# A change to a kernel

A Trainium2 kernel in Tile. Each change is traced through the code before it is run; then its result is given, and at the end why.

## The inputs

From the reference program:

~~~python
D_MODEL = 1024
BATCH = 1
SEQ = 4096
DEPTH = 1
A_DK = 128
A_DV = 128
A_HEADS = D_MODEL // (2 * A_DV)
CONV_K = 4
B_DK = 128
B_DV = 128
B_HEADS = D_MODEL // (2 * B_DV)
ROPE_BASE = 10000.0
CHUNK = 64
N_GROUPS = 8
EXPERTS_PER_GROUP = 8
N_EXPERTS = N_GROUPS * EXPERTS_PER_GROUP
TOP_K = 2
D_EXPERT = 256
EPS = 1e-6
A_QK = A_HEADS * A_DK
A_V = A_HEADS * A_DV
A_CONV = 2 * A_QK + A_V
B_QK = B_HEADS * B_DK
B_V = B_HEADS * B_DV
D_MIX = A_V + B_V
IN_SIZES = (A_QK, A_QK, A_V, A_V, A_HEADS, A_HEADS, B_QK, B_QK, B_V, B_V)
D_IN = sum(IN_SIZES)
kernel_name = "hybrid_deltanet_retention_hmoe"
_drawn_inputs = setup_inputs
def setup_inputs(seed: int = 0) -> dict:
    key = jax.random.key(seed)
    ks = jax.random.split(key, 20)
    f32 = jnp.float32
    def nrm(k, shape, scale):
        return jax.random.normal(k, shape, f32) * scale
    def gain(k, shape):
        return 1.0 + 0.02 * jax.random.normal(k, shape, f32)
    x = nrm(ks[0], (BATCH, SEQ, D_MODEL), 1.0)
    attn_norm = gain(ks[1], (DEPTH, D_MODEL))
    w_in = nrm(ks[2], (DEPTH, D_MODEL, D_IN), D_MODEL ** -0.5)
    conv_a = nrm(ks[3], (DEPTH, CONV_K, A_CONV), CONV_K ** -0.5)
    a_log = jnp.log(jax.random.uniform(ks[4], (DEPTH, A_HEADS), f32, 1.0, 16.0))
    dt = jnp.exp(jax.random.uniform(ks[5], (DEPTH, A_HEADS), f32, math.log(1e-3), math.log(1e-1)))
    dt_bias = dt + jnp.log(-jnp.expm1(-dt))
    norm_a = gain(ks[6], (DEPTH, A_DV))
    norm_b = gain(ks[7], (DEPTH, B_V))
    w_out = nrm(ks[8], (DEPTH, D_MIX, D_MODEL), D_MIX ** -0.5)
    ffn_norm = gain(ks[9], (DEPTH, D_MODEL))
    w_router_group = nrm(ks[10], (DEPTH, D_MODEL, N_GROUPS), D_MODEL ** -0.5)
    w_router_expert = nrm(ks[11], (DEPTH, D_MODEL, N_EXPERTS), D_MODEL ** -0.5)
    w_gate = nrm(ks[12], (DEPTH, N_EXPERTS, D_MODEL, D_EXPERT), D_MODEL ** -0.5)
    w_up = nrm(ks[13], (DEPTH, N_EXPERTS, D_MODEL, D_EXPERT), D_MODEL ** -0.5)
    w_down = nrm(ks[14], (DEPTH, N_EXPERTS, D_EXPERT, D_MODEL), D_EXPERT ** -0.5)
    final_norm = gain(ks[15], (D_MODEL,))
    return {"x": x, "attn_norm": attn_norm, "w_in": w_in, "conv_a": conv_a,
            "a_log": a_log, "dt_bias": dt_bias, "norm_a": norm_a, "norm_b": norm_b,
            "w_out": w_out, "ffn_norm": ffn_norm, "w_router_group": w_router_group,
            "w_router_expert": w_router_expert, "w_gate": w_gate, "w_up": w_up,
            "w_down": w_down, "final_norm": final_norm}
def setup_inputs(seed=0):
    import zlib
    import numpy as np
    out = dict(_drawn_inputs(seed))
    spreads = {}
    factors = {'norm_a': 14.963, 'norm_b': 15.061, 'final_norm': 8.196, 'ffn_norm': 5.98}
    for name, (base, spread) in spreads.items():
        noise = np.random.default_rng([zlib.crc32(name.encode()), seed]).standard_normal(out[name].shape)
        drawn = base * np.exp(spread * noise) if base else spread * noise
        out[name] = jnp.asarray(drawn.astype(out[name].dtype))
    for name, factor in factors.items():
        out[name] = (out[name] * factor).astype(out[name].dtype)
    return out
~~~

## The kernel

This version passes the check below. Parts that the changes do not touch are left out, as marked.

~~~python
import math
from contextlib import ExitStack
import numpy as np
import concourse.bass as bass
import concourse.tile as tile
from concourse import mybir
F32 = mybir.dt.float32
F32R = mybir.dt.float32r
BF = mybir.dt.bfloat16
I32 = mybir.dt.int32
AF = mybir.ActivationFunctionType
OP = mybir.AluOpType
PSUM = bass.MemoryType.PSUM
DRAM = bass.MemoryType.DRAM
P = 128
D = 1024
KC = D // P
T = 512
NT = T // P
EPS = 1e-6
# ... lines 21 to 24 left out
NEXP, NGRP, EPG, DE = 64, 8, 8, 256
LEVELS = (1, 2, 4, 8, 16, 32, 64)
C_ID, C_UT, C_ONE, C_NEG = 0, 128, 256, 384
# ... lines 28 to 31 left out
C_N = C_CB + 512
def constants(S):
    i = np.arange(P)
    J, I = np.meshgrid(i, i, indexing="ij")
# ... lines 36 to 54 left out
def rows(ap, off, pat):
    return bass.AP(tensor=ap.tensor, offset=ap.offset + off, ap=pat)
def mixer(tc, x, attn_norm, w_in, conv_a, a_log, dt_bias, norm_a, norm_b, cst, rope, mixed):
    nc = tc.nc
    S = x.shape[-2]
    DIN = w_in.shape[-1]
    with ExitStack() as ctx:
        cp = ctx.enter_context(tc.tile_pool(name="c", bufs=1))
        wp = ctx.enter_context(tc.tile_pool(name="w", bufs=2))
        xp = ctx.enter_context(tc.tile_pool(name="x", bufs=2))
        hp = ctx.enter_context(tc.tile_pool(name="h", bufs=1))
        gp = ctx.enter_context(tc.tile_pool(name="g", bufs=2))
        sp = ctx.enter_context(tc.tile_pool(name="s", bufs=2))
        pacc = ctx.enter_context(tc.tile_pool(name="pa", bufs=2, space=PSUM))
        ptr = ctx.enter_context(tc.tile_pool(name="pt", bufs=2, space=PSUM))
        psm = ctx.enter_context(tc.tile_pool(name="ps", bufs=4, space=PSUM))
        C = cp.tile([P, C_N], F32, name="cst")
        nc.sync.dma_start(C, cst)
        ident = C[:, C_ID:C_ID + P]
# ... lines 74 to 80 left out
        pp = ptr.tile([P, 512], F32, name="tr")
# ... lines 82 to 93 left out
        ex = cp.tile([P, 16], F32, name="ex")
# ... lines 95 to 102 left out
        hh = hp.tile([P, KC, T], F32R, name="hh")
        hl = hp.tile([P, KC, T], F32R, name="hl")
        def load_w(c0, n):
            wh = wp.tile([P, KC, 264], F32R, name="wh")
            wl = wp.tile([P, KC, 264], F32R, name="wl")
            for k in range(KC):
                if k % 4 == 0:
                    raw = wp.tile([P, 4, 264], F32, name="wraw")
                    nc.sync.dma_start(raw[:, :, :n], rows(w_in, c0 + k * P * DIN, [[DIN, P], [P * DIN, 4], [1, n]]))
                sc = pcol[:, 48 + k:49 + k]
# ... lines 113 to 118 left out
            a = pacc.tile([P, T], F32, name="acc")
# ... lines 120 to 127 left out
            a = pacc.tile([P, T], F32, name="acc")
# ... lines 129 to 134 left out
        def silu_gate(a, nrm, n):
            th = gp.tile([P, 256], F32, name="th", bufs=1)
# ... lines 137 to 141 left out
        def norm_out(po, e, gs, t0, col):
            ss = sp.tile([P, 2], F32, name="ss", bufs=4)
            jk = sp.tile([P, P], BF, name="jk", bufs=2)
# ... lines 145 to 165 left out
                    tr = ptr.tile([P, 4, P], F32, name="tr")
# ... lines 167 to 242 left out
def gdn_pair(tc, sb, pr, co, gs, qkv, vt, L):
    nc = tc.nc
    sp, gp, ptr, psm, ex, Sa = L["sp"], L["gp"], L["ptr"], L["psm"], L["ex"], L["Sa"]
    ident, neg, C, norm_out = L["ident"], L["neg"], L["C"], L["norm_out"]
    BETA, GC, NEGC, EGC, DEC, ELAST = range(6)
    t0 = sb * T
    col = lambda w, c, h: co[:, w, 4 * c + h:4 * c + h + 1]
# ... lines 250 to 254 left out
    jk = sp.tile([P, P], BF, name="jk", bufs=2)
    for i, h in enumerate(hs):
        tr = ptr.tile([P, NT, P], F32, name="tr")
# ... lines 258 to 262 left out
        tr = ptr.tile([P, NT, P], F32, name="tr")
# ... lines 264 to 276 left out
    at, qd, am = [], [], []
    for i, h in enumerate(hs):
        tr = ptr.tile([P, NT, P], F32, name="tr")
# ... lines 280 to 283 left out
        tr = ptr.tile([P, NT, P], F32, name="tr")
# ... lines 285 to 293 left out
        a_ = gp.tile([P, NT, P], F32, name="at")
# ... lines 295 to 308 left out
    X, U = [None, None], [None, None]
    idb = ident[:, None, :].to_broadcast([P, NT, P])
    for li, m in enumerate(LEVELS):
# ... lines 312 to 317 left out
        for i in range(2):
# ... lines 319 to 321 left out
                tr = ptr.tile([P, NT, P], F32, name="tr")
                for c in range(NT):
                    nc.tensor.transpose(tr[:, c], u[:, c], ident)
                xx = gp.tile([P, NT, P], F32, name="X")
# ... lines 326 to 331 left out
            ws = gp.tile([P, NT, P], F32, name="ws")
# ... lines 333 to 342 left out
    for c in range(NT):
# ... lines 344 to 361 left out
        for i, h in enumerate(hs):
            nc.tensor.matmul(pS[:, i], kd[:, i, c], y[:, i], start=True, stop=True)
        for i, h in enumerate(hs):
            nc.vector.scalar_tensor_tensor(Sa[:, h], Sa[:, h], col(ELAST, c, h), pS[:, i], op0=OP.mult, op1=OP.add)
        norm_out(po, tk[:, EQ, c::4], gs[c], t0 + c * P, 256 * pr)
def ret_pair(tc, sb, pr, L):
    nc = tc.nc
    sp, gp, ptr, psm, Sb = L["sp"], L["gp"], L["ptr"], L["psm"], L["Sb"]
    ident, utri, C, norm_out = L["ident"], L["utri"], L["C"], L["norm_out"]
    load_w, proj_n, silu_gate, rope, nrow = L["load_w"], L["proj_n"], L["silu_gate"], L["rope"], L["nrow"]
    t0 = sb * T
    hs = (2 * pr, 2 * pr + 1)
    rt = gp.tile([P, NT, 192], F32, name="rt")
    nc.sync.dma_start(rt, rows(rope, t0 * 192, [[192, P], [P * 192, NT], [1, 192]]))
    qk = []
    for c0 in (QB, KB):
        w = load_w(c0 + 256 * pr, 256)
        for i in range(NT):
            a = proj_n(w, i, 256)[:, :256].rearrange("p (h s d) -> p h s d", h=2, s=2)
            b = sp.tile([P, 2, 2, 64], F32, name="rb")
# ... lines 382 to 384 left out
            nc.vector.tensor_tensor(o.rearrange("p h s d -> p (h s) d"), a.rearrange("p h s d -> p (h s) d"),
                                    cos[:, None, :].to_broadcast([P, 4, 64]), op=OP.mult)
            for s in range(2):
                nc.vector.tensor_tensor(b[:, :, s], a[:, :, 1 - s], sin[:, s:s + 1].to_broadcast([P, 2, 64]), op=OP.mult)
            nc.gpsimd.tensor_tensor(o.rearrange("p h s d -> p (h s d)"), o.rearrange("p h s d -> p (h s d)"),
                                    b.rearrange("p h s d -> p (h s d)"), op=OP.add)
            qk.append(o.rearrange("p h s d -> p h (s d)"))
    vs = []
    w = load_w(VB + 256 * pr, 256)
    for i in range(NT):
        a = proj_n(w, i, 256)
        v = gp.tile([P, 2, P], F32, name="rv", bufs=5)
        for j, h in enumerate(hs):
            nc.scalar.activation(v[:, j], a[:, j * P:j * P + P], AF.Copy, scale=C[:, C_CV + h:C_CV + h + 1])
        vs.append(v)
    w = load_w(GB + 256 * pr, 256)
    gs = []
    for i in range(NT):
        a = proj_n(w, i, 256)
        gs.append(silu_gate(a, nrow[:, 128 + 256 * pr:384 + 256 * pr].rearrange("p (a b) -> p a b", a=1), 1))
    for c in range(NT):
        q, k = qk[c], qk[NT + c]
        tr = ptr.tile([P, 4, P], F32, name="tr")
        for j in range(2):
            nc.tensor.transpose(tr[:, j], q[:, j], ident)
            nc.tensor.transpose(tr[:, 2 + j], k[:, j], ident)
        qkt = gp.tile([P, 4, P], F32, name="qkt")
        nc.scalar.activation(qkt, tr, AF.Copy)
# ... lines 413 to 416 left out
        nc.vector.tensor_tensor(am, pA, utri[:, None, :].to_broadcast([P, 2, P]), op=OP.mult)
        po = psm.tile([P, 2, P], F32, name="sm")
        for j, h in enumerate(hs):
            nc.tensor.matmul(po[:, j], qkt[:, j], Sb[:, h], start=True, stop=False)
            nc.tensor.matmul(po[:, j], am[:, j], vs[c][:, j], start=False, stop=True)
        pS = psm.tile([P, 2, P], F32, name="sm")
        for j, h in enumerate(hs):
            nc.tensor.matmul(pS[:, j], k[:, j], vs[c][:, j], start=True, stop=True)
        s = Sb[:, hs[0]:hs[0] + 2]
        nc.vector.tensor_tensor(s, pS, s, op=OP.add)
# ... lines 427 to 439 stand in the diff
    c = np.zeros((P, C2_N), np.float32)
    c[:64, C2_LT:C2_LT + 64] = i[None, :64] < i[:64, None]
    c[:, C2_I64:C2_I64 + 64] = i[None, :64]
    c[:, C2_TH:C2_TH + 32] = 128.0 * i[None, :32]
    c[:, C2_REV:C2_REV + 8] = 8.0 - i[None, :8]
    c[:, C2_P] = i
# ... lines 446 to 453 stand in the diff
        self.hi, self.lo = hi, lo
def mm3(nc, out, pairs):
    n = len(pairs)
    for i, (a, b) in enumerate(pairs):
        nc.tensor.matmul(out, a.hi, b.hi, start=(i == 0), stop=False)
        nc.tensor.matmul(out, a.hi, b.lo, start=False, stop=False)
        nc.tensor.matmul(out, a.lo, b.hi, start=False, stop=(i == n - 1))
def post(tc, x, mixed, w_out, ffn_norm, wrg, wre, cst2, x1, tab, perm, info, out):
    nc = tc.nc
    S = x.shape[-2]
    with ExitStack() as ctx:
        cp = ctx.enter_context(tc.tile_pool(name="c1", bufs=1))
        wp = ctx.enter_context(tc.tile_pool(name="w1", bufs=2))
        ap = ctx.enter_context(tc.tile_pool(name="a1", bufs=2))
        sp = ctx.enter_context(tc.tile_pool(name="s1", bufs=2))
        pacc = ctx.enter_context(tc.tile_pool(name="pa1", bufs=3, space=PSUM))
        ptr = ctx.enter_context(tc.tile_pool(name="pt1", bufs=3, space=PSUM))
        psm = ctx.enter_context(tc.tile_pool(name="ps1", bufs=2, space=PSUM))
        C = cp.tile([P, C2_N], F32, name="cst2")
        nc.sync.dma_start(C, cst2)
        ident = C[:, C2_ID:C2_ID + P]
        usb = cp.tile([P, P], BF, name="usb")
        nc.vector.tensor_copy(usb, C[:, C2_US:C2_US + P])
        oneb = cp.tile([P, P], BF, name="oneb")
        nc.vector.tensor_copy(oneb, C[:, C2_ONE:C2_ONE + P])
        ex = cp.tile([P, 8], F32, name="ex")
        nc.gpsimd.memset(ex, -0.5)
        zt = cp.tile([P, 512], F32, name="zt")
        nc.gpsimd.memset(zt, 0.0)
        n = NEXP * (S + P) * 8 // (P * 512)
        nc.sync.dma_start(bass.AP(tensor=tab.tensor, offset=tab.offset, ap=[[n * 512, P], [512, n], [1, 512]]),
                                  zt[:, None, :].to_broadcast([P, n, 512]))
        n = S * D // (P * 512)
        nc.sync.dma_start(bass.AP(tensor=out.tensor, offset=out.offset, ap=[[n * 512, P], [512, n], [1, 512]]),
                          zt[:, None, :].to_broadcast([P, n, 512]))
        prow = cp.tile([8, P], F32, name="prow1")
        nc.sync.dma_start(prow, rows(ffn_norm, 0, [[P, 8], [1, P]]))
        pc = cp.tile([P, 8], F32, name="pcol1")
        pp = ptr.tile([P, 4, P], F32, name="tr")
        nc.tensor.transpose(pp[:, 0, :8], prow, ident[:8, :8])
        nc.vector.tensor_copy(pc, pp[:, 0, :8])
        wrr = cp.tile([P, KC, 72], F32, name="wrr")
        nc.sync.dma_start(wrr[:, :, 0:8], rows(wrg, 0, [[8, P], [P * 8, KC], [1, 8]]))
        nc.sync.dma_start(wrr[:, :, 8:72], rows(wre, 0, [[64, P], [P * 64, KC], [1, 64]]))
        wr = Split(cp.tile([P, KC, 72], F32R, name="wrh"), cp.tile([P, KC, 72], F32R, name="wrl"))
        for k in range(KC):
            nc.vector.tensor_scalar(wrr[:, k], wrr[:, k], pc[:, k:k + 1], None, op0=OP.mult)
        nc.scalar.activation(wr.hi, wrr, AF.Copy)
        nc.vector.tensor_tensor(wr.lo, wrr, wr.hi.bitcast(F32), op=OP.subtract)
        wo = Split(cp.tile([P, KC, D], F32R, name="woh"), cp.tile([P, KC, D], F32R, name="wol"))
        for k in range(KC):
            raw = wp.tile([P, D], F32, name="wraw1", bufs=3)
            nc.sync.dma_start(raw, rows(w_out, k * P * D, [[D, P], [1, D]]))
            nc.scalar.activation(wo.hi[:, k], raw, AF.Copy)
            nc.vector.tensor_tensor(wo.lo[:, k], raw, wo.hi[:, k].bitcast(F32), op=OP.subtract)
        oacc = cp.tile([P, 64], BF, name="oacc")
        nc.gpsimd.memset(oacc, 0.0)
        oaf = cp.tile([P, 64], F32, name="oaf")
        nc.gpsimd.memset(oaf, 0.0)
        rev = C[:, C2_REV:C2_REV + 8]
        def split_t(src, hi, lo, sl):
            for q in range(2):
                tr = ptr.tile([P, 4, P], F32, name="tr")
                for j in range(4):
                    nc.tensor.transpose(tr[:, j], src[:, (4 * q + j) * P:(4 * q + j + 1) * P], ident)
# ... lines 519 to 522 left out
        for sb in range(S // T):
            t0 = sb * T
            rst = sp.tile([P, 8], F32, name="rst")
            xT = Split(ap.tile([P, KC, T], F32R, name="xh", bufs=1), ap.tile([P, KC, T], F32R, name="xl", bufs=1))
# ... lines 527 to 534 left out
                    a = pacc.tile([P, T], F32, name="acc")
# ... lines 536 to 545 left out
            lp = pacc.tile([P, T], F32, name="acc")
# ... lines 547 to 549 left out
            tr = ptr.tile([P, 4, P], F32, name="tr")
            for i in range(NT):
                nc.tensor.transpose(tr[:, i, :72], lt[:, i * P:i * P + P], ident[:72, :72])
            L = sp.tile([P, NT, 72], F32, name="L")
# ... lines 554 to 556 left out
            def t4(n=None):
                cnt[0] += 1
                return sp.tile([P, NT] if n is None else [P, NT, n], F32, name=f"r{cnt[0]}")
# ... lines 560 to 577 left out
            gl = L[:, :, 0:8]
            gmx, gk, goh = first_max(gl)
# ... lines 580 to 591 left out
            nc.vector.tensor_tensor(p2, m2, m1, op=OP.subtract)
# ... lines 593 to 600 left out
            for e, kk in zip(E, (k1, k2)):
                nc.vector.scalar_tensor_tensor(e, gk, -8.0, kk, op0=OP.mult, op1=OP.subtract)
                nc.vector.tensor_scalar(e, e, 72.0, None, op0=OP.add)
            OH = []
            for oh in (oh1, oh2):
                o = sp.tile([P, NT, 8, 8], BF, name=f"OH{len(OH)}")
                nc.vector.tensor_tensor(o, goh[:, :, :, None].to_broadcast([P, NT, 8, 8]),
                                        oh[:, :, None, :].to_broadcast([P, NT, 8, 8]), op=OP.mult)
                OH.append(o.rearrange("p t g e -> p t (g e)"))
            ob = sp.tile([P, NT, 64], BF, name="ob")
# ... lines 611 to 618 left out
            for o, q in zip(OH, pos):
                tm = t4(64)
                nc.vector.tensor_tensor(tm, pf, o, op=OP.mult)
                nc.vector.tensor_reduce(q, tm, axis=AX, op=OP.add)
            osum = sp.tile([P, 64], F32, name="osum")
            nc.vector.tensor_reduce(osum, ob.rearrange("p t e -> p e t"), axis=AX, op=OP.add)
            nc.vector.tensor_add(oaf, oaf, osum)
            nc.vector.tensor_copy(oacc, oaf)
            R = sp.tile([P, 2, NT, 8], F32, name="R")
            nc.gpsimd.iota(R[:, 0, :, 0], pattern=[[P, NT]], base=t0, channel_multiplier=1,
                           allow_small_or_imprecise_dtypes=True)
            nc.gpsimd.iota(R[:, 1, :, 0], pattern=[[P, NT]], base=t0, channel_multiplier=1,
                           allow_small_or_imprecise_dtypes=True)
            nc.gpsimd.memset(R[:, :, :, 5:6], 1.0)
            nc.gpsimd.memset(R[:, :, :, 6:8], 0.0)
            di = sp.tile([P, 2, NT], I32, name="di")
            for j in range(2):
                nc.vector.tensor_copy(R[:, j, :, 1], E[1 - j])
                nc.vector.tensor_copy(R[:, j, :, 2], pos[1 - j])
                nc.vector.tensor_copy(R[:, j, :, 3], (w1, w2)[j])
                nc.vector.tensor_copy(R[:, j, :, 4], rst[:, 4:8])
                nc.vector.scalar_tensor_tensor(di[:, j], E[j], float(S + P), pos[j], op0=OP.mult, op1=OP.add)
            for j in range(2):
                for i in range(NT):
                    st = nc.gpsimd.indirect_dma_start(
                        out=tab, out_offset=bass.IndirectOffsetOnAxis(ap=di[:, j, i:i + 1], axis=0),
                        in_=R[:, j, i], in_offset=None)
                    for o in scat:
                        tc.declare_no_dep(st.ins, o.ins, reason="rows of other slots")
                    scat.append(st)
        cn = psm.tile([P, NT, 64], F32, name="pf")
        nc.tensor.matmul(cn[:, 0], oneb, oacc, start=True, stop=True)
        nc.tensor.matmul(cn[:64, 1, 0:2], oacc, oneb[:, 0:2], start=True, stop=True)
        cr = sp.tile([P, 64], F32, name="cr")
        nc.vector.tensor_copy(cr, cn[:, 0])
        q = sp.tile([64, 16], F32, name="q")
# ... lines 655 to 666 stand in the diff
        nc.vector.scalar_tensor_tensor(jk, oh, 1.0, C[:64, C2_CAP:C2_CAP + 64], op0=OP.mult, op1=OP.mult,
                                       accum_out=cc(4))
        nc.vector.scalar_tensor_tensor(cc(11), cc(4), 1.0 / 1024, cc(3), op0=OP.mult, op1=OP.add)
        pr = psm.tile([P, NT, 64], F32, name="pf")
        nc.tensor.matmul(pr[:, 0], C[:64, C2_P:C2_P + 1].to_broadcast([64, P]), oh, start=True, stop=True)
        nc.tensor.matmul(pr[:, 1], cc(11).to_broadcast([64, P]), ident[:64, :64], start=True, stop=True)
        pi = sp.tile([1, 64], I32, name="pi")
        nc.vector.tensor_copy(pi, pr[:1, 0])
        nc.sync.dma_start(perm, pi)
        rk = sp.tile([P, 64], F32, name="rk")
        nc.vector.tensor_copy(rk, pr[:, 1])
        nc.sync.dma_start(info[:, 0:64], rk)
        nc.vector.tensor_tensor(cc(5), cc(0), cc(4), op=OP.subtract)
        nc.vector.scalar_tensor_tensor(jk[:, :32], C[:64, C2_TH:C2_TH + 32], cc(5), C[:64, C2_ONE:C2_ONE + 32],
                                       op0=OP.is_lt, op1=OP.mult, accum_out=cc(6))
        pm = psm.tile([P, NT, 64], F32, name="pf")
        nc.tensor.matmul(pm[:64, 0, 0:2], C[:64, C2_US:C2_US + 64], cc(6).to_broadcast([64, 2]), start=True, stop=True)
        nc.tensor.matmul(pm[:, 0, 2:4], C[:64, C2_ONE:C2_ONE + P], cc(6).to_broadcast([64, 2]), start=True, stop=True)
        nc.vector.tensor_copy(cc(7), pm[:64, 0, 0:1])
        nc.vector.tensor_add(cc(8), cc(7), cc(6))
        io = sp.tile([64, 3, NOV], F32, name="io")
        nc.gpsimd.iota(io[:, 0], pattern=[[1, NOV]], base=0, channel_multiplier=0, allow_small_or_imprecise_dtypes=True)
        nc.vector.tensor_scalar(io[:, 1], io[:, 0], cc(7), None, op0=OP.is_ge)
        nc.vector.scalar_tensor_tensor(io[:, 1], io[:, 0], cc(8), io[:, 1], op0=OP.is_lt, op1=OP.mult)
        nc.vector.tensor_scalar(io[:, 2], io[:, 0], 128.0, cc(4), op0=OP.mult, op1=OP.add)
        nc.vector.tensor_scalar(cc(9), cc(7), 128.0, None, op0=OP.mult)
        nc.vector.tensor_scalar(io[:, 2], io[:, 2], cc(9), None, op0=OP.subtract)
        nc.vector.tensor_mul(io[:, 2], io[:, 2], io[:, 1])
        po = psm.tile([P, NT, 64], F32, name="pf")
        pof = po.rearrange("p a b -> p (a b)")
        nc.tensor.matmul(pof[:, 0:NOV], C[:64, C2_P:C2_P + 1].to_broadcast([64, P]), io[:, 1], start=True, stop=True)
        nc.tensor.matmul(pof[:, NOV:2 * NOV], C[:64, C2_ONE:C2_ONE + P], io[:, 2], start=True, stop=True)
        ov = sp.tile([P, 2 * NOV + 1], F32, name="ov")
        nc.vector.tensor_copy(ov[:, :2 * NOV], pof)
        nc.vector.tensor_copy(ov[:, 2 * NOV:], pm[:, 0, 2:3])
        nc.sync.dma_start(info[:, 64:64 + 2 * NOV + 1], ov)
def moe(tc, ffn_norm, w_gate, w_up, w_down, final_norm, cst2, x1, tab, perm, info, out):
    nc = tc.nc
    S = out.shape[-2]
# ... lines 706 to 720 stand in the diff
        nc.sync.dma_start(inf, info)
        C = cp.tile([P, C2_N], F32, name="cst2m")
        nc.sync.dma_start(C, cst2)
        ident = C[:, C2_ID:C2_ID + P]
        i64 = C[:, C2_I64:C2_I64 + 64]
        prow = cp.tile([8, P], F32, name="prow2")
        nc.sync.dma_start(prow, rows(ffn_norm, 0, [[P, 8], [1, P]]))
        pc = cp.tile([P, 8], F32, name="pcol2")
        pp = ptr.tile([P, 4, P], F32, name="tr")
        nc.tensor.transpose(pp[:, 0, :8], prow, ident[:8, :8])
        nc.vector.tensor_copy(pc, pp[:, 0, :8])
        fn = cp.tile([P, D], F32, name="fn")
        nc.sync.dma_start(fn, rows(final_norm, 0, [[0, P], [1, D]]))
        nc.vector.tensor_scalar(fn, fn, -1.0, None, op0=OP.add)
        ex = cp.tile([P, 1], F32, name="ex2")
        nc.gpsimd.memset(ex, -0.5)
# ... lines 737 to 779 stand in the diff
            nc.vector.tensor_reduce(v(0), lk, axis=mybir.AxisListType.X, op=OP.add)
            nc.vector.tensor_copy(ix[:, 2, :n], v(0))
            nc.vector.tensor_copy(v(5), ix[:, 2, :n])
            nc.vector.tensor_tensor(v(0), v(0), v(5), op=OP.subtract)
            nc.vector.scalar_tensor_tensor(v(1), v(0), 1024.0, w(2), op0=OP.mult, op1=OP.is_le)
            if loop:
                nc.vector.tensor_scalar(v(2), w(1), 100.0, 1000.0, op0=OP.mult, op1=OP.add)
                nc.vector.tensor_mul(v(1), v(1), v(2))
            else:
                nc.vector.tensor_scalar(v(1), v(1), 1000.0, None, op0=OP.mult)
            nc.vector.tensor_add(v(0), v(5), v(1))
            sec = v(SEC)
            nc.vector.tensor_tensor(sec, v(0), selfkey, op=OP.is_lt)
            nc.vector.tensor_mul(sec, sec, w(5))
# ... lines 794 to 897 stand in the diff
    with tc.tile_pool(name="dr", bufs=1, space=DRAM) as dp:
        mixed = mixed_in if mixed_in is not None else dp.tile([S, D], F32, name="mixed")
        x1 = dp.tile([S, D], F32, name="x1")
        tab = dp.tile([NEXP * (S + P), 8], F32, name="tab")
        perm = dp.tile([1, 64], I32, name="perm")
        info = dp.tile([P, 64 + 2 * NOV + 1], F32, name="info")
        if parts & 1:
            mixer(tc, x, attn_norm, w_in, conv_a, a_log, dt_bias, norm_a, norm_b, cst, rope, mixed)
        if parts & 2:
            post(tc, x, mixed, w_out, ffn_norm, wrg, wre, cst2, x1, tab, perm, info, out)
        if parts & 4:
            moe(tc, ffn_norm, w_gate, w_up, w_down, final_norm, cst2, x1, tab, perm, info, out)
_INS = ["x", "attn_norm", "w_in", "conv_a", "a_log", "dt_bias", "norm_a", "norm_b", "w_out", "ffn_norm",
        "w_router_group", "w_router_expert", "w_gate", "w_up", "w_down", "final_norm"]
def kernel(**inputs):
    import concourse.bacc as bacc
    from concourse.bass_utils import run_bass_kernel_spmd
    arrays = {n: np.ascontiguousarray(inputs[n]) for n in _INS}
    S = arrays["x"].shape[1]
    arrays["cst"], arrays["rope"] = constants(S)
# ... lines 918 to 922 left out
    out = nc.dram_tensor("out_0_dram", (1, S, D), F32, kind="ExternalOutput").ap()
# ... lines 924 to 927 left out
~~~

## The check

Each version is built for the chip and then run in the instruction-level simulator with its race detector on. The run must end, and the outputs must be finite and agree with the reference within bounds. A version can fail by a data race, a semaphore race, a deadlock, NaN or inf, wrong values, a read of memory that it has not written, or a refusal by the build. The simulator fills memory that was never written with NaN and refuses most reads of bytes that still belong to an earlier tile. Tile gives a tile its slot at its first write; tiles of one tag take their slots in the order in which the code first writes them, while other ready work may be reordered; a deadlock over slots is found when the kernel is built.

## Change 1, to the kernel above

~~~diff
--- before.py
+++ after.py
@@ -427,13 +427,14 @@
         cb = C[:, C_CB + hs[0] * P:C_CB + hs[0] * P + 256].rearrange("p (a b) -> p a b", a=2)
         nc.gpsimd.tensor_tensor(s, s, cb, op=OP.mult)
         norm_out(po, C[:, C_EF + hs[0]:C_EF + hs[0] + 2], gs[c], t0 + c * P, 512 + 256 * pr)
-C2_LT, C2_I64, C2_TH, C2_REV, C2_P, C2_US, C2_ONE, C2_ID, C2_KEY, C2_CAP, C2_N = (
-    0, 64, 128, 160, 168, 169, 297, 425, 553, 649, 713)
-SHALF = 32
+C2_LT, C2_I64, C2_TH, C2_REV, C2_P, C2_US, C2_ONE, C2_ID, C2_KEY, C2_CAP, C2_G, C2_GL, C2_GG, C2_N = (
+    0, 64, 128, 160, 168, 169, 297, 425, 553, 681, 745, 753, 761, 825)
 NOV = 128
-CAPS = ([256] * 2 + [224] * 2 + [208] * 2 + [192] * 5 + [176] * 3 + [160] * 8 + [144] * 10
-        + [128] * 13 + [112] * 10 + [96] * 6 + [80] * 3)
-ORDER = [r for p in zip(range(SHALF), range(SHALF, NEXP)) for r in p]
+HALF = NEXP // 2
+CAPS = [256, 232, 212, 196, 188, 180, 176, 168, 160, 156, 152, 148, 144, 140, 136, 134, 132, 130,
+        128, 128, 124, 120, 118, 116, 112, 108, 104, 100, 96, 92, 84, 76]
+ORDER = ([r for k in range(16) for r in (k, 16 + k)] + [r for k in range(16) for r in (16 + k, k)])
+NTILE = [1 + (CAPS[r] > P) for r in ORDER]
 def constants2():
     i = np.arange(P)
     J, I = np.meshgrid(i, i, indexing="ij")
@@ -446,8 +447,12 @@
     c[:, C2_US:C2_US + P] = I > J
     c[:, C2_ONE:C2_ONE + P] = 1.0
     c[:, C2_ID:C2_ID + P] = I == J
-    c[:, C2_KEY:C2_KEY + 96] = [i for i, r in enumerate(ORDER) for _ in range(2 if r < SHALF else 1)]
+    c[:, C2_KEY:C2_KEY + sum(NTILE)] = [i for i, n in enumerate(NTILE) for _ in range(n)]
     c[:, C2_CAP:C2_CAP + 64] = [CAPS[r] for r in ORDER]
+    g = np.arange(8)
+    c[:, C2_G:C2_G + 8] = i[:, None] // 8 == g
+    c[:, C2_GL:C2_GL + 8] = g < i[:, None] // 8
+    c[:, C2_GG:C2_GG + 64] = (g[None, :] < g[:, None]).ravel()
     return c
 class Split:
     def __init__(self, hi, lo):
@@ -655,12 +660,31 @@
         cc = lambda i: q[:, i:i + 1]
         nc.vector.tensor_copy(cc(0), cn[:64, 1, 0:1])
         jk = sp.tile([64, 64], F32, name="jk1")
-        nc.vector.scalar_tensor_tensor(jk, cr[:64], cc(0), C[:64, C2_ONE:C2_ONE + 64], op0=OP.is_gt, op1=OP.mult,
-                                       accum_out=cc(1))
-        nc.vector.scalar_tensor_tensor(jk, cr[:64], cc(0), C[:64, C2_LT:C2_LT + 64], op0=OP.is_equal, op1=OP.mult,
-                                       accum_out=cc(2))
-        nc.vector.tensor_add(cc(3), cc(1), cc(2))
-        nc.vector.tensor_scalar(cc(10), cc(3), SHALF - 0.5, -(NEXP - 1.0), op0=OP.is_gt, op1=OP.mult)
+        gr = sp.tile([64, 4, 8], F32, name="gr")
+        gi = sp.tile([64, 8], I32, name="gi")
+        gt, gk, gh = gr[:, 0], gr[:, 1], gr[:, 2]
+        nc.vector.tensor_reduce(gt, cr[:64].rearrange("p (g e) -> p g e", g=8), axis=mybir.AxisListType.X, op=OP.add)
+        gq = sp.tile([64, 2, 8, 8], F32, name="gq")
+        row = gt[:, None, :].to_broadcast([64, 8, 8])
+        col = gt[:, :, None].to_broadcast([64, 8, 8])
+        nc.vector.tensor_tensor(gq[:, 0], row, col, op=OP.is_gt)
+        nc.vector.tensor_tensor(gq[:, 1], row, col, op=OP.is_equal)
+        nc.vector.tensor_tensor(gq[:, 1], gq[:, 1], C[:64, C2_GG:C2_GG + 64].rearrange("p (a b) -> p a b", a=8), op=OP.mult)
+        nc.vector.tensor_tensor(gq[:, 0], gq[:, 0], gq[:, 1], op=OP.add)
+        nc.vector.tensor_reduce(gk, gq[:, 0], axis=mybir.AxisListType.X, op=OP.add)
+        nc.vector.tensor_scalar(gi, gk, 0.5, 0.25, op0=OP.mult, op1=OP.add)
+        nc.vector.tensor_copy(gk, gi)
+        nc.vector.tensor_scalar(gi, gk, 0.5, -0.25, op0=OP.mult, op1=OP.add)
+        nc.vector.tensor_copy(gh, gi)
+        nc.vector.scalar_tensor_tensor(gk, gh, -2.0, gk, op0=OP.mult, op1=OP.add)
+        nc.vector.scalar_tensor_tensor(gt, gk, 1.0, C[:64, C2_G:C2_G + 8], op0=OP.mult, op1=OP.mult, accum_out=cc(12))
+        nc.vector.scalar_tensor_tensor(jk, cr[:64], cc(0), C[:64, C2_LT:C2_LT + 64], op0=OP.is_equal, op1=OP.mult)
+        nc.vector.scalar_tensor_tensor(jk, cr[:64], cc(0), jk, op0=OP.is_gt, op1=OP.add)
+        nc.vector.scalar_tensor_tensor(jk.rearrange("p (g e) -> p g e", g=8), gk[:, :, None].to_broadcast([64, 8, 8]),
+                                       cc(12), jk.rearrange("p (g e) -> p g e", g=8), op0=OP.is_equal, op1=OP.mult,
+                                       accum_out=cc(3))
+        nc.vector.tensor_scalar(cc(10), cc(3), HALF / 2 - 0.5, -float(NEXP), op0=OP.is_gt, op1=OP.mult)
+        nc.vector.scalar_tensor_tensor(cc(10), cc(10), HALF + 1.0, cc(12), op0=OP.add, op1=OP.mult)
         nc.vector.scalar_tensor_tensor(cc(3), cc(3), 2.0, cc(10), op0=OP.mult, op1=OP.add)
         oh = sp.tile([64, 64], F32, name="oh")
         nc.vector.tensor_scalar(oh, C[:64, C2_I64:C2_I64 + 64], cc(3), None, op0=OP.is_equal)
@@ -706,15 +730,15 @@
     TS = S + P
     orow = bass.AP(tensor=out.tensor, offset=out.offset, ap=[[D, S], [1, D]])
     BIG = 16384.0
+    NX, NGU, NDN = 11, 4, 2
     with ExitStack() as ctx:
         cp = ctx.enter_context(tc.tile_pool(name="c2", bufs=1))
         wp = ctx.enter_context(tc.tile_pool(name="w2", bufs=2))
         ap = ctx.enter_context(tc.tile_pool(name="a2", bufs=2))
         sp = ctx.enter_context(tc.tile_pool(name="s2", bufs=2))
         pacc = ctx.enter_context(tc.tile_pool(name="pa2", bufs=2, space=PSUM))
-        py = ctx.enter_context(tc.tile_pool(name="py2", bufs=4, space=PSUM))
+        py = ctx.enter_context(tc.tile_pool(name="py2", bufs=2, space=PSUM))
         ptr = ctx.enter_context(tc.tile_pool(name="pt2", bufs=2, space=PSUM))
-        ctx.enter_context(tc.manual_schedule(engines={mybir.EngineType.SP}))
         pm = cp.tile([1, 64], I32, name="pm")
         nc.sync.dma_start(pm, perm)
         inf = cp.tile([P, 64 + 2 * NOV + 1], F32, name="inf")
@@ -737,43 +761,40 @@
         rk = inf[:, 0:64]
         ovi = cp.tile([1, 2 * NOV + 1], I32, name="ovi")
         nc.vector.tensor_copy(ovi, inf[:1, 64:])
-        xgs = [cp.tile([P, D], F32, name=f"xg{i}") for i in range(5)]
+        xgs = [cp.tile([P, D], F32, name=f"xg{i}") for i in range(NX)]
         for t in xgs:
             nc.gpsimd.memset(t, 0.0)
         def expert(e):
             return nc.sync.value_load(e, min_val=0, max_val=NEXP - 1)
-        def weights(e):
-            ws = []
-            for j in range(3):
-                raw = wp.tile([P, 4, T], F32, name="raw", bufs=4)
+        class Weights:
+            def __init__(self, e):
+                self.e, self.reg, self.gu, self.raw, self.dn = e, None, [None, None], None, None
+            def index(self):
+                if self.reg is None:
+                    self.reg = expert(self.e)
+                return bass.ds(self.reg, 1)
+            def fetch(self, j):
                 if j < 2:
+                    self.gu[j] = r = wp.tile([P, 4, T], F32, name="gu", bufs=NGU)
                     for s, w in ((0, w_gate), (1, w_up)):
-                        src = w[0, bass.ds(e, 1), j * T:j * T + T, :].rearrange("a (k p) d -> p (a k) d", p=P)
-                        nc.sync.dma_start(raw[:, :, s * DE:s * DE + DE], src)
+                        src = w[0, self.index(), j * T:j * T + T, :].rearrange("a (k p) d -> p (a k) d", p=P)
+                        nc.sync.dma_start(r[:, :, s * DE:s * DE + DE], src)
                 else:
-                    raw = raw.rearrange("p (a b) d -> p a (b d)", a=2)
-                    nc.sync.dma_start(raw, w_down[0, bass.ds(e, 1)].rearrange("a (k p) d -> p (a k) d", p=P))
-                shp = [P, 4, T] if j < 2 else [P, 2, D]
-                w = Split(wp.tile(shp, F32R, name="wh2", bufs=5), wp.tile(shp, F32R, name="wl2", bufs=5))
-                if j < 2:
-                    for k in range(4):
-                        sc = pc[:, 4 * j + k:4 * j + k + 1]
-                        nc.scalar.activation(w.hi[:, k], raw[:, k], AF.Copy, scale=sc)
-                        nc.vector.scalar_tensor_tensor(w.lo[:, k], raw[:, k], sc, w.hi[:, k].bitcast(F32),
-                                                       op0=OP.mult, op1=OP.subtract)
-                else:
-                    for k in range(2):
-                        nc.scalar.activation(w.hi[:, k], raw[:, k], AF.Copy)
-                        nc.gpsimd.tensor_tensor(w.lo[:, k], raw[:, k], w.hi[:, k].bitcast(F32), op=OP.subtract)
-                ws.append(w)
-            return ws
-        SEC, IVAL, HR, CW = 1, 2, 3, 4
+                    self.raw = wp.tile([P, 2, D], F32, name="dn", bufs=NDN)
+                    nc.sync.dma_start(self.raw, w_down[0, self.index()].rearrange("a (k p) d -> p (a k) d", p=P))
+            def split(self):
+                self.dn = Split(wp.tile([P, 2, D], F32R, name="dh"), wp.tile([P, 2, D], F32R, name="dl"))
+                for k in range(2):
+                    nc.scalar.activation(self.dn.hi[:, k], self.raw[:, k], AF.Copy)
+                    nc.vector.tensor_tensor(self.dn.lo[:, k], self.raw[:, k], self.dn.hi[:, k].bitcast(F32),
+                                            op=OP.subtract)
+        SEC, RST, WT = 1, 3, 4
         def meta(M, n, selfkey, loop):
-            f = sp.tile([P, 6, 12], F32, name="mf")
-            ix = sp.tile([P, 3, 12], I32, name="mi")
+            f = sp.tile([P, 6, 16], F32, name="mf")
+            ix = sp.tile([P, 3, 16], I32, name="mi")
             v = lambda i: f[:, i, :n]
-            w = lambda i: M[:, :, i]
-            lk = sp.tile([P, 12, 64], F32, name="lk", bufs=1)[:, :n]
+            w = lambda i: M[:, :n, i]
+            lk = sp.tile([P, 16, 64], F32, name="lk", bufs=1)[:, :n]
             nc.vector.tensor_tensor(lk, i64[:, None, :].to_broadcast([P, n, 64]),
                                     w(1)[:, :, None].to_broadcast([P, n, 64]), op=OP.is_equal)
             nc.vector.tensor_tensor(lk, lk, rk[:, None, :].to_broadcast([P, n, 64]), op=OP.mult)
@@ -794,104 +815,209 @@
             for j, m in ((0, w(5)), (1, sec)):
                 nc.vector.scalar_tensor_tensor(v(5), m, -BIG, w(0), op0=OP.mult, op1=OP.add)
                 nc.vector.tensor_scalar(ix[:, j, :n], v(5), BIG, None, op0=OP.add)
-            nc.vector.tensor_scalar(v(HR), w(4), 0.5, None, op0=OP.mult)
-            nc.vector.tensor_tensor(v(CW), v(HR), w(4), op=OP.mult)
-            nc.vector.tensor_mul(v(CW), v(CW), w(3))
+            nc.vector.tensor_copy(v(RST), w(4))
+            nc.vector.tensor_scalar(v(WT), w(3), 0.5, None, op0=OP.mult)
             return f, ix
-        done = []
+        done, gathers = [], []
         def free_of(ins, others, why):
             for o in others:
                 tc.declare_no_dep(ins, o, reason=why)
-        def tile_(ws, f, ix, n, xg, R, same):
-            col = lambda i: f[:, i, n:n + 1]
-            idx = lambda i: bass.IndirectOffsetOnAxis(ap=ix[:R, i, n:n + 1], axis=0)
-            nc.gpsimd.indirect_dma_start(out=xg[:R], out_offset=None, in_=x1, in_offset=idx(0),
-                                         bounds_check=S - 1, oob_is_err=False)
-            xT = Split(ap.tile([P, KC, P], F32R, name="gh"), ap.tile([P, KC, P], F32R, name="gl"))
-            for q in range(2):
-                tr = ptr.tile([P, 4, P], F32, name="tr")
-                for j in range(4):
-                    nc.tensor.transpose(tr[:, j], xg[:, (4 * q + j) * P:(4 * q + j + 1) * P], ident)
-                s = (slice(None), slice(4 * q, 4 * q + 4))
-                nc.scalar.activation(xT.hi[s], tr, AF.Copy)
-                nc.vector.tensor_tensor(xT.lo[s], tr, xT.hi[s].bitcast(F32), op=OP.subtract)
-            gy = nc.gpsimd.indirect_dma_start(out=xg[:R], out_offset=None, in_=orow, in_offset=idx(1),
-                                              bounds_check=S - 1, oob_is_err=False)
-            free_of(gy.ins, same, "an expert's tokens are distinct")
-            a = pacc.tile([P, T], F32, name="acc")
-            mm3(nc, a, [(Split(xT.hi[:, k], xT.lo[:, k]),
-                         Split(ws[k // 4].hi[:, k % 4], ws[k // 4].lo[:, k % 4])) for k in range(KC)])
-            th = ap.tile([P, DE], F32, name="th2")
-            nc.scalar.activation(th, a[:, :DE], AF.Tanh, scale=col(HR))
-            nc.vector.scalar_tensor_tensor(th, th, 1.0, a[:, :DE], op0=OP.add, op1=OP.mult)
-            nc.vector.scalar_tensor_tensor(th, a[:, DE:], col(CW), th, op0=OP.mult, op1=OP.mult)
-            tr = ptr.tile([P, 4, P], F32, name="tr")
-            for j in range(2):
-                nc.tensor.transpose(tr[:, j], th[:, j * P:j * P + P], ident)
-            hT = Split(ap.tile([P, 2, P], F32R, name="hth"), ap.tile([P, 2, P], F32R, name="htl"))
-            nc.scalar.activation(hT.hi, tr[:, :2], AF.Copy)
-            nc.vector.tensor_tensor(hT.lo, tr[:, :2], hT.hi.bitcast(F32), op=OP.subtract)
-            for h in range(2):
-                y = py.tile([P, T], F32, name="y")
-                s = slice(h * T, h * T + T)
-                mm3(nc, y, [(Split(hT.hi[:, k], hT.lo[:, k]), Split(ws[2].hi[:, k, s], ws[2].lo[:, k, s]))
-                            for k in range(2)])
-                nc.vector.tensor_tensor(xg[:, s], y, xg[:, s], op=OP.add)
-            ss = sp.tile([P, 2], F32, name="ss2", bufs=4)
-            g = ap.tile([P, D], F32, name="g", bufs=2)
-            nc.scalar.activation(g, xg, AF.Square, accum_out=ss[:, 0:1])
-            nc.vector.tensor_scalar(ss[:, 0:1], ss[:, 0:1], 1.0 / D, EPS, op0=OP.mult, op1=OP.add)
-            nc.gpsimd.tensor_tensor(ss[:, 1:2], ss[:, 0:1], ex, op=OP.pow)
-            nc.vector.tensor_scalar(ss[:, 1:2], ss[:, 1:2], -1.0, col(SEC), op0=OP.add, op1=OP.mult)
-            nc.vector.tensor_scalar(ss[:, 1:2], ss[:, 1:2], 1.0, None, op0=OP.add)
-            g = ap.tile([P, D], F32, name="g", bufs=2)
-            nc.scalar.activation(g, fn, AF.Copy, scale=col(SEC), bias=1.0)
-            nc.vector.scalar_tensor_tensor(xg, xg, ss[:, 1:2], g, op0=OP.mult, op1=OP.mult)
-            so = nc.gpsimd.indirect_dma_start(out=orow, out_offset=idx(0), in_=xg[:R], in_offset=None,
-                                              bounds_check=S - 1, oob_is_err=False)
-            free_of(so.ins, [i for p in done for i in p], "rows of other tokens, or gathered above")
-            done.append((gy.ins, so.ins))
-            return so.ins
+        class Rows:
+            def __init__(self, place, fx, n, xg, R):
+                self.place, (self.f, self.ix), self.n, self.xg, self.R = place, fx, n, xg, R
+                self.G = -(-R // 16) * 16
+            def col(self, i):
+                return self.f[:, i, self.n:self.n + 1]
+            def idx(self, i):
+                return bass.IndirectOffsetOnAxis(ap=self.ix[:self.G, i, self.n:self.n + 1], axis=0)
+            def gather(self):
+                nc.gpsimd.indirect_dma_start(out=self.xg[:self.G], out_offset=None, in_=x1, in_offset=self.idx(0),
+                                             bounds_check=S - 1, oob_is_err=False)
+            def scale(self):
+                self.xs = ap.tile([P, D], F32, name="xs", bufs=4)
+                nc.scalar.activation(self.xs, self.xg, AF.Copy, scale=self.col(RST))
+            def turn(self, xT, o):
+                R = self.R
+                for q in range(2):
+                    tr = ptr.tile([P, 4, P], F32, name="tr")
+                    for j in range(4):
+                        nc.tensor.transpose(tr[:, j, :R], self.xs[:R, (4 * q + j) * P:(4 * q + j + 1) * P],
+                                            ident[:R, :R])
+                    nc.vector.tensor_tensor(xT[:, 4 * q:4 * q + 4, o:o + R], tr[:, :, :R],
+                                            pc[:, 4 * q:4 * q + 4, None].to_broadcast([P, 4, R]), op=OP.mult)
+            def down(self, w, h, o):
+                R, self.y = self.R, []
+                for c in range(2):
+                    y = py.tile([P, T], F32, name="y")
+                    s = slice(c * T, c * T + T)
+                    mm3(nc, y[:R], [(Split(h.hi[:, k, o:o + R], h.lo[:, k, o:o + R]),
+                                     Split(w.hi[:, k, s], w.lo[:, k, s])) for k in range(2)])
+                    self.y.append(y)
+            def gather_y(self):
+                gy = nc.gpsimd.indirect_dma_start(out=self.xg[:self.G], out_offset=None, in_=orow,
+                                                  in_offset=self.idx(1), bounds_check=S - 1, oob_is_err=False)
+                gathers.append(gy.ins)
+                free_of(gy.ins, [so for e, so in done if e >= self.place - 1],
+                        "neighbours in the order share no token")
+            def add(self):
+                R = self.R
+                for c in range(2):
+                    s = slice(c * T, c * T + T)
+                    nc.vector.scalar_tensor_tensor(self.xg[:R, s], self.y[c][:R], self.f[:R, WT, self.n:self.n + 1],
+                                                   self.xg[:R, s], op0=OP.mult, op1=OP.add)
+            def square(self):
+                self.ss = sp.tile([P, 2], F32, name="ss2", bufs=4)
+                j = ap.tile([P, D], BF, name="jx2", bufs=1)
+                nc.scalar.activation(j, self.xg, AF.Square, accum_out=self.ss[:, 0:1])
+            def rms(self):
+                ss = self.ss
+                nc.vector.tensor_scalar(ss[:, 0:1], ss[:, 0:1], 1.0 / D, EPS, op0=OP.mult, op1=OP.add)
+                nc.gpsimd.tensor_tensor(ss[:, 1:2], ss[:, 0:1], ex, op=OP.pow)
+            def gain(self):
+                self.g = ap.tile([P, D], F32, name="g")
+                nc.scalar.activation(self.g, fn, AF.Copy, scale=self.col(SEC), bias=1.0)
+            def norm(self):
+                ss = self.ss
+                nc.vector.tensor_scalar(ss[:, 1:2], ss[:, 1:2], -1.0, self.col(SEC), op0=OP.add, op1=OP.mult)
+                nc.vector.tensor_scalar(ss[:, 1:2], ss[:, 1:2], 1.0, None, op0=OP.add)
+                nc.vector.scalar_tensor_tensor(self.xg, self.xg, ss[:, 1:2], self.g, op0=OP.mult, op1=OP.mult)
+            def scatter(self):
+                so = nc.gpsimd.indirect_dma_start(out=orow, out_offset=self.idx(0), in_=self.xg[:self.G],
+                                                  in_offset=None, bounds_check=S - 1, oob_is_err=False)
+                free_of(so.ins, gathers + [i for _, i in done], "rows of other tokens, or gathered before")
+                done.append((self.place, so.ins))
+        class Expert:
+            def __init__(self, w, tiles):
+                self.w, self.tiles = w, tiles
+                self.R = sum(t.R for t in tiles)
+            def each(self, f):
+                for t in self.tiles:
+                    getattr(t, f)()
+            def turn(self):
+                self.xT = ap.tile([P, KC, 2 * P], F32, name="xT")
+                for i, t in enumerate(self.tiles):
+                    t.turn(self.xT, i * P)
+            def up(self):
+                R = self.R
+                self.g = pacc.tile([P, 2, 2 * P], F32, name="g")
+                self.u = pacc.tile([P, 2, 2 * P], F32, name="u")
+                for b in range(4):
+                    for k in range(KC):
+                        nc.tensor.matmul((self.g, self.u)[b // 2][:, b % 2, :R],
+                                         self.w.gu[k // 4][:, k % 4, b * P:b * P + P], self.xT[:, k, :R],
+                                         start=(k == 0), stop=(k == KC - 1))
+            def silu(self):
+                R = self.R
+                g, u = self.g[:, :, :R], self.u[:, :, :R]
+                h = ap.tile([P, 2, 2 * P], F32, name="h")[:, :, :R]
+                hi, lo = (ap.tile([P, 2, 2 * P], F32R, name=n)[:, :, :R] for n in ("hh", "hl"))
+                nc.scalar.activation(h, g, AF.Tanh, scale=0.5)
+                nc.vector.scalar_tensor_tensor(h, h, 1.0, g, op0=OP.add, op1=OP.mult)
+                nc.vector.tensor_tensor(h, h, u, op=OP.mult)
+                nc.scalar.activation(hi, h, AF.Copy)
+                nc.vector.tensor_tensor(lo, h, hi.bitcast(F32), op=OP.subtract)
+                self.h = Split(hi, lo)
+            def down(self):
+                for i, t in enumerate(self.tiles):
+                    t.down(self.w.dn, self.h, i * P)
         G = 8
         tabe = tab.rearrange("(e s) w -> e s w", e=NEXP)
+        first = np.cumsum([0] + NTILE)
         def table(i0):
-            M = sp.tile([P, 12, 8], F32, name="M")
-            n = 0
+            M = sp.tile([P, 16, 8], F32, name="M")
             for i in range(i0, i0 + G):
-                k = 2 if ORDER[i] < SHALF else 1
-                e = expert(pm[0:1, i:i + 1])
-                src = tabe[bass.ds(e, 1), 0:k * P, :].rearrange("e (s p) w -> p (e s) w", p=P)
+                n, k = int(first[i] - first[i0]), NTILE[i]
+                src = tabe[bass.ds(expert(pm[0:1, i:i + 1]), 1), 0:k * P, :].rearrange("e (s p) w -> p (e s) w", p=P)
                 nc.sync.dma_start(M[:, n:n + k], src)
-                n += k
-            key = C[:, C2_KEY + i0 * 3 // 2:C2_KEY + i0 * 3 // 2 + 12]
-            return meta(M, 12, key, False)
-        nxt = table(0)
-        t = 0
-        for i in range(NEXP):
-            if i % G == 0:
-                f, ix = nxt
-                n = 0
-            ws = weights(expert(pm[0:1, i:i + 1]))
-            if i % G == 2 and i + G < NEXP:
-                nxt = table(i - 2 + G)
-            same, R = [], CAPS[ORDER[i]]
-            while R > 0:
-                same.append(tile_(ws, f, ix, n, xgs[t % len(xgs)], min(R, P), same))
-                R -= P
-                n += 1
-                t += 1
+            n = int(first[i0 + G] - first[i0])
+            key = C[:, C2_KEY + int(first[i0]):C2_KEY + int(first[i0]) + n]
+            return lambda: meta(M, n, key, False)
+        with tc.manual_schedule():
+            W = [Weights(pm[0:1, e:e + 1]) for e in range(NEXP)]
+            gq = [(e, j) for e in range(NEXP) for j in range(2)]
+            dq = list(range(NEXP))
+            def fetch_gu(e):
+                while gq and 2 * gq[0][0] + gq[0][1] <= 2 * e + NGU + 1:
+                    n, j = gq.pop(0)
+                    W[n].fetch(j)
+            def fetch_dn(e):
+                while dq and dq[0] <= e + NDN:
+                    W[dq.pop(0)].fetch(2)
+            X, tb, pend = [], {}, {}
+            def new(e):
+                if e < NEXP:
+                    if e % G == 0:
+                        tb[e // G] = pend[e // G]()
+                    ts = []
+                    for i in range(NTILE[e]):
+                        t = int(first[e]) + i
+                        ts.append(Rows(e, tb[e // G], t - int(first[e - e % G]), xgs[t % NX],
+                                       min(P, CAPS[ORDER[e]] - i * P)))
+                    X.append(Expert(W[e], ts))
+                    X[e].each("gather")
+            pend[0] = table(0)
+            fetch_gu(-1)
+            fetch_dn(-1)
+            for e in (0, 1, 2):
+                new(e)
+            for e in (0, 1):
+                X[e].each("scale")
+            X[0].turn()
+            for e in range(NEXP + 2):
+                c, n, m, p, q = (X[i] if 0 <= i < len(X) else None for i in (e, e + 1, e + 2, e - 1, e - 2))
+                if e % G == 3 and e + 5 < NEXP:
+                    pend[(e + 5) // G] = table(e + 5)
+                if p:
+                    p.each("gather_y")
+                new(e + 3)
+                if n:
+                    n.turn()
+                if c:
+                    c.up()
+                    fetch_gu(e)
+                if q:
+                    for t in q.tiles:
+                        t.square()
+                        t.rms()
+                        t.gain()
+                    for t in q.tiles:
+                        t.norm()
+                        t.scatter()
+                if c:
+                    c.w.split()
+                    fetch_dn(e)
+                if m:
+                    m.each("scale")
+                if c:
+                    c.silu()
+                if p:
+                    p.down()
+                    p.each("add")
         K = nc.values_load(ovi[0:1, 2 * NOV:2 * NOV + 1], min_val=0, max_val=NOV)
         with tc.For_i(0, K, 1) as j:
-            e = expert(ovi[0:1, bass.ds(j, 1)])
+            w = Weights(ovi[0:1, bass.ds(j, 1)])
+            w.index()
             o = nc.sync.value_load(ovi[0:1, bass.ds(j + NOV, 1)], min_val=0, max_val=S - 1)
-            M = sp.tile([P, 12, 8], F32, name="M")
-            nc.sync.dma_start(M[:, 0], tab[bass.ds(e * TS + o, P), :])
+            M = sp.tile([P, 16, 8], F32, name="M")
+            nc.sync.dma_start(M[:, 0], tab[bass.ds(w.reg * TS + o, P), :])
             sk = sp.tile([P, 2], F32, name="sk")
             nc.sync.dma_start(sk[:, 0:1], info[:, bass.ds(j + 64, 1)])
             nc.vector.tensor_scalar(sk[:, 1:2], sk[:, 0:1], 100.0, 1000.0, op0=OP.mult, op1=OP.add)
-            f, ix = meta(M[:, :1], 1, sk[:, 1:2], True)
+            fx = meta(M, 1, sk[:, 1:2], True)
             done.clear()
-            tile_(weights(e), f, ix, 0, xgs[0], P, [])
+            gathers.clear()
+            for i in range(3):
+                w.fetch(i)
+            w.split()
+            x = Expert(w, [Rows(NEXP + 2, fx, 0, xgs[0], P)])
+            for f in ("gather", "scale"):
+                x.each(f)
+            x.turn()
+            x.up()
+            x.silu()
+            x.down()
+            for f in ("gather_y", "add", "square", "rms", "gain", "norm", "scatter"):
+                x.each(f)
 def body(tc, x, attn_norm, w_in, conv_a, a_log, dt_bias, norm_a, norm_b, w_out, ffn_norm, wrg, wre,
          w_gate, w_up, w_down, final_norm, cst, rope, cst2, out, parts=7, mixed_in=None):
     S = x.shape[-2]
~~~

### Trace

1. Hunks in order.
   - Constants: new `CAPS` (32 entries), `ORDER`, `NTILE`, and columns `C2_G`, `C2_GL`, `C2_GG`.
   - `constants2`: fills those columns, and the key for `sum(NTILE)` tiles.
   - `post`: the permutation now ranks groups, splits them into halves, and ranks experts within a half; new tiles `gr`, `gi`, `gq`, and `cc(12)`.
   - `moe` pools: `py2` goes 4 to 2, the SP-only manual schedule is removed, and there are 11 `xg` tiles.
   - Weights: raw fp32 `gu` (4) and `dn` (2), with only the down weights split.
   - `meta`: 12 becomes 16; columns `RST`, `WT`.
   - `tile_` becomes `Rows`/`Expert`, with stages in a software pipeline under `tc.manual_schedule()`; the overflow loop is rewritten.

2. Constant widths. Caps above 128 run from 256 down to 130: 18 values, each twice in `ORDER`. That gives 36 two-tile and 28 one-tile experts, 100 tiles. The key field 553..681 holds 128. `C2_CAP` 681..745, `C2_G` to 753, `C2_GL` to 761, `C2_GG` to 825: no overlap. The first eight places are ranks 0,16,1,17,2,18,3,19, giving 14 tiles. Later blocks give 12, and the block at 32 gives 14. All fit in 16.

3. Permutation. `gq[:, 0]` counts larger totals plus ties of lower index, so `gk` is a rank 0..7. Rank*0.5+0.25 into I32 gives, under rounding to nearest, 0,1,1,2,2,3,3,4. Halving with -0.25 gives 0,0,0,1,1,1,1,2 for those eight. The remainder `gk-2*gh` is 0,1,1,0,0,1,1,0, so each half has four groups and 32 experts. Truncation would break this; the Trainium skill does not say how a float-to-int write rounds, and the offsets suit nearest.

4. Places. For half 0, `cc(10)` is 0 and the place is 2r. `ORDER[2r]` is r for r=0..31 (place 32 gives 16). For half 1 with r<16 the place is 2r+33: r=0 gives 33 and `ORDER[33]`=0. With r=16 it is 32-64+33=1 and `ORDER[1]`=16; r=31 gives 31, and `ORDER[31]`=31. This is a bijection with matching caps. `cc(12)` has its writer (the `accum_out`) before its reads, and `q` has 16 columns.

5. Does the claim "neighbours in the order share no token" hold? A token's two experts come from one group (`goh` times `oh`), and a group lies in one half. Halves own even and odd places, so neighbours differ in group. In trip e, `gather_y` for place e-1 precedes the scatter of e-2, and `done` holds places up to e-3, that is place-2, so the filter removes nothing. Same-parity sharing at distance 2 keeps its gather-after-scatter dependency. A later scatter of the same row is ordered through its own gather into `xg`.

6. `xg` reuse. In trip e, `new(e + 3)` gathers before e-2 scatters, so six experts are live. Places 0..5 have 2+2+2+2+2+1=11 tiles. Places 30..35 (ranks 15,31,16,0,17,1) have 2+1+2+2+2+2=11. Places 32..37 have 2+2+2+2+1+2=11. `NX` is 11, so `t % NX` never meets a live tile.

7. Slots.
   - `gu`: `fetch_gu(-1)` loads indices 0..3; after `up(e)` it loads 2e+4 and 2e+5 over 2e and 2e+1, already read in program order.
   - `dn`: 0 and 1 are loaded, then e+2 after `split` of e.
   - `dh`/`dl` and `hh`/`hl`: e and e-1 are live, two slots each.
   - `xT`: e and e+1. `xs`: at most 4 at the start, later 2.
   - Gain `g`: two tiles of one expert, two slots.
   - `mf`/`mi`: block b+1's `meta` comes in trip 8b+5; block b-1's last use is the scatter in trip 8b+1.

8. Can `y` lock? `Expert.down` writes y0,y1 for the first tile and y2,y3 for the second, before `p.each("add")`, with two slots. TensorE waits at y2 for y0's release, which is VectorE's add of the first tile. Earlier VectorE work in that trip is turn, norm, split and silu; silu needs `up(e)`, which TensorE issued before `down`. The add needs only y0 and y1. No cycle arises with order held per engine, as the old `engines={SP}` argument suggests. Whether the builder allocates in one global order is not visible.

9. PSUM: `g` and `u` take 2 slots each at 2 KiB, giving 4 banks, plus 2 `y` and 2 `tr`: 8. In `g`, two start groups share a bank one after the other. As the Trainium skill states, the start flag clears bits, not data, so the finished block survives. Every column read, `:R`, has been written.

10. SBUF per partition: constants with 11 tiles about 55.6 KB, weights 81,920 bytes, activations 55,296 (`xs` 16,384, `xT` 16,384, `h` family 12,288, `g` 8,192, `jx2` 2,048), small tiles about 6.5 KB. Near 195 KiB, below 208.

11. Arithmetic. `xs` is the row times `RST`; `turn` multiplies by `pc`, replacing the scaled weights. `h` is (tanh(g/2)+1)*g*u, and `WT` is half the route weight, so the product is silu. Each DVE op has at most one PSUM tensor input. `f` columns 1, 3, 4 do not clash with the temporary 5. `F32` by `F32` and `F32R` by `F32R` pairs are kept uniform.

12. Rows between `R` and `G`. Cap 232 has a second tile with R=104 and G=112. If the count exceeds 232, rows 104..111 hold valid entries: `ix` tests only `w(5)`. They would be gathered and scattered without `y`, possibly normalised early, and the overflow loop would then add onto them. This gives wrong values only when an expert overflows a cap not divisible by 16. Otherwise the table rows are zeros and the index is `BIG`, out of bounds and skipped. Caps total 9092 against 8192 routes, and the counts on the checked input cannot be formed from this page.

13. Stale rows: `xg` is memset to 0.0 and later rows stay finite; `RST` is 0 for empty entries. No NaN path.

14. Overflow loop: `w.index()` loads `reg` before `w.reg * TS + o`; M row 0 is written before `meta(M, 1, ...)`; `done` and `gathers` are cleared. All objects it uses are set.

15. Weighing: no certain fault stands. Possible ones are step 12 (wrong values on overflow), then step 8 under a global allocation order, then rounding in step 3. The riskiest new access is the unordered scatter beside the neighbour's gather, closed by the half-by-parity places in `cc(10)`. The forecast is a pass, with wrong values as the main risk.

Verdict before the run: it passes the check (chance of passing: 69 in 100).

### Result

The version passed the check.

## Why change 1 passed

A near version deadlocked:

~~~text
DeadlockException: Deadlock detected!
Tile y_32288 (needed by I-32289, InstMatmult from kernel.py::463) is waiting for a slot of tag 'y' (without tag= or offset=, a tile's tag is its name) of pool 'py2' (bufs=2); all of that tag's slots are held by y_32274, y_32281.
Tile gu_32370 (needed by I-32380, InstDMACopy from kernel.py::781) is waiting for a slot of tag 'gu' (without tag= or offset=, a tile's tag is its name) of pool 'w2' (bufs=4); all of that tag's slots are held by gu_32133, gu_32145, gu_32239, gu_32251.
If the tiles on a line above must be live at the same time, raise bufs= for their tag or give some of them another tag.
  line 1050, in kernel: with tile.TileContext(nc) as tc:
~~~

From that version to this one:

~~~diff
--- before.py
+++ after.py
@@ -978,5 +978,4 @@
                 if q:
                     for t in q.tiles:
-                        t.add()
                         t.square()
                         t.rms()
@@ -994,4 +993,5 @@
                 if p:
                     p.down()
+                    p.each("add")
         K = nc.values_load(ovi[0:1, 2 * NOV:2 * NOV + 1], min_val=0, max_val=NOV)
         with tc.For_i(0, K, 1) as j:
~~~

The weak place is the pair of `y` slots. `py2` has `bufs=2`, and `down` writes two `y` tiles per token tile, so a two-tile expert's `p.down()` needs four. TensorE stops at the third until an add frees one of the first two.

Here `p.each("add")` directly follows `p.down()`. The VectorE work queued before those adds (`meta` in some trips, then `turn`, `rms`, `norm`, `split`, `silu`) needs only TensorE work issued before `down`, and `gather_y` was issued earlier in the trip. The first two adds can run, and the slots turn over.

The near version called `t.add()` in the `q` block, one trip later. Its VectorE order then put `n.turn()` of that trip first, and that needs transposes queued on TensorE behind the blocked matmul. The message shows this: `y_32288` waits while `y_32274` and `y_32281` hold both slots. The `gu_32370` line is likely a consequence: four `gu` tiles are held because the `up` matmuls that release them also sit behind that `y`.

The deciding rule is Tile's, from the message and the section on the check: a tile takes a slot at its first write and waits until one is released. That the queued order holds is shown by the code's `tc.manual_schedule()` and the near run. Nothing from the near version reached a chip.

The trace in hindsight. The forecast was right. Step 8 decided it: the third `y` waits on an add that needs nothing behind it on TensorE.

Two statements are false and one list is short. Step 8, "The add needs only y0 and y1": each add also reads the `xg` rows filled by `gather_y`. Step 12, "`ix` tests only `w(5)`": row 1 tests `sec`, which is `w(5)` times a key comparison. Step 8's list of earlier VectorE work omits the `tensor_scalar` of `rms` and, in some trips, `meta`; neither needs TensorE work queued behind `down`.

The pass settles step 8's allocation-order doubt and, in the simulator, step 3's rounding. Step 8 had guessed at the per-engine order.

Step 12's second fault is still in the passing code: rows from `R` to `G` are scattered without `y`. An overflow of a cap not divisible by 16 was not shown by any run; by the printed `meta` lines, such a row whose partner expert has an earlier place and did not overflow is normalised in the main loop and again in the overflow loop.

To carry over. When a software pipeline under a fixed order produces more PSUM tiles per stage than its tag has slots, check that the instruction releasing the first one has nothing before it on its own engine that needs work queued behind the blocked writer.
